# A change to a kernel

A Trainium2 kernel in raw Bass. Each change is traced through the code before it is run; then its result is given, and at the end why.

## The inputs

From the reference program:

~~~python
D_MODEL = 1024
BATCH = 1
SEQ = 512
DEPTH = 1
CHUNK = 64
Q_BLOCK = 128
MEM_LEN = 256
SB_HEADS = 8
SB_HEAD_DIM = 64
SB_W = SB_HEADS * SB_HEAD_DIM
RET_HEADS = 8
RET_QK_DIM = 64
RET_V_DIM = 128
RET_QK_W = RET_HEADS * RET_QK_DIM
RET_V_W = RET_HEADS * RET_V_DIM
ROPE_BASE = 10000.0
IN_SPLITS = (SB_W, SB_W, SB_W, RET_QK_W, RET_QK_W, RET_V_W, RET_V_W, D_MODEL, D_MODEL)
IN_W = sum(IN_SPLITS)
X_HEADS = 4
X_HEAD_DIM = D_MODEL // X_HEADS
N_EXPERTS = 32
TOP_K = 4
D_FF = D_MODEL
SWIGLU_LIMIT = 7.0
SWIGLU_ALPHA = 1.702
EXPERT_BLOCK = 128
NORM_EPS = 1e-5
kernel_name = "hybrid_stickbreak_retention_xattn_moe"
_drawn_inputs = setup_inputs
def setup_inputs(seed: int = 0) -> dict:
    key = jax.random.key(seed)
    ks = jax.random.split(key, 20)
    f32 = jnp.float32
    def w(k, shape, fan_in):
        return jax.random.normal(k, shape, f32) * fan_in ** -0.5
    def gain(k, shape):
        return 1.0 + 0.02 * jax.random.normal(k, shape, f32)
    L = DEPTH
    return {
        "x": jax.random.normal(ks[0], (BATCH, SEQ, D_MODEL), f32),
        "mem": jax.random.normal(ks[1], (BATCH, MEM_LEN, D_MODEL), f32),
        "g_mix": gain(ks[2], (L, D_MODEL)),
        "w_in": w(ks[3], (L, D_MODEL, IN_W), D_MODEL),
        "w_sb_o": w(ks[4], (L, SB_W, D_MODEL), SB_W),
        "w_ret_o": w(ks[5], (L, RET_V_W, D_MODEL), RET_V_W),
        "w_mix_out": w(ks[6], (L, D_MODEL, D_MODEL), D_MODEL),
        "g_xattn": gain(ks[7], (L, D_MODEL)),
        "g_mem": gain(ks[8], (L, D_MODEL)),
        "w_cq": w(ks[9], (L, D_MODEL, D_MODEL), D_MODEL),
        "w_ckv": w(ks[10], (L, D_MODEL, 2 * D_MODEL), D_MODEL),
        "w_co": w(ks[11], (L, D_MODEL, D_MODEL), D_MODEL),
        "g_moe": gain(ks[12], (L, D_MODEL)),
        "w_router": w(ks[13], (L, D_MODEL, N_EXPERTS), D_MODEL),
        "b_router": 0.01 * jax.random.normal(ks[14], (L, N_EXPERTS), f32),
        "w_exp_in": w(ks[15], (L, N_EXPERTS, D_MODEL, 2 * D_FF), D_MODEL),
        "b_exp_in": 0.01 * jax.random.normal(ks[16], (L, N_EXPERTS, 2 * D_FF), f32),
        "w_exp_out": w(ks[17], (L, N_EXPERTS, D_FF, D_MODEL), D_FF),
        "b_exp_out": 0.01 * jax.random.normal(ks[18], (L, N_EXPERTS, D_MODEL), f32),
        "g_final": gain(ks[19], (D_MODEL,)),
    }
def setup_inputs(seed=0):
    import zlib
    import numpy as np
    out = dict(_drawn_inputs(seed))
    spreads = {}
    factors = {'g_xattn': 3.022,
     'g_mem': 4.384,
     'b_exp_in': 37.054,
     'b_exp_out': 42.805,
     'g_final': 8.027,
     'g_moe': 5.034,
     'b_router': 7.202}
    for name, (base, spread) in spreads.items():
        noise = np.random.default_rng([zlib.crc32(name.encode()), seed]).standard_normal(out[name].shape)
        drawn = base * np.exp(spread * noise) if base else spread * noise
        out[name] = __import__('jax').numpy.asarray(drawn.astype(out[name].dtype))
    for name, factor in factors.items():
        out[name] = (out[name] * factor).astype(out[name].dtype)
    return out
~~~

## The kernel

This version passes the check below. Parts that the changes do not touch are left out, as marked.

~~~python
from contextlib import ExitStack
import numpy as np
import concourse.bass as bass
from concourse import mybir
ALU = mybir.AluOpType
# ... lines 6 to 11 stand in the diff
T = 512
TT = T // P
D = 1024
KT = D // P
# ... lines 16 to 20 left out
NE = 32
TOPK = 4
# ... lines 23 to 26 left out
BC = 3 * D // 2
# ... lines 28 to 30 left out
RAWE = 6
CH = 2048
PC = CH // 2
SPL = 6
AHEAD = 5
EC = 12
EP = 2 * EC
POOL = (9, 14, 18, 20, 22)
# ... lines 39 to 56 left out
        self.out0 = prev.get(self.owner, 0)
def lay_slabs():
    slabs, chunk, tile, outs = {}, 0, 0, {"act": 0, "dve": 0}
# ... lines 60 to 68 left out
        slabs[s.name] = s
# ... lines 70 to 90 left out
def layer_kernel(nc, x, mem, g_mix, w_in, w_sb_o, w_ret_o, w_mix_out, g_xattn, g_mem, w_cq, w_ckv, w_co,
                 g_moe, w_router, b_router, w_exp_in, b_exp_in, w_exp_out, b_exp_out, g_final,
                 c_mats, c_rot, c_dec, out):
    slabs, DENSE, outs_total = lay_slabs()
    assert DENSE % RAW == 0 and EC % RAWE == 0 and EP % SPL == 0
    DP = 2 * DENSE
    y_main = nc.dram_tensor("y_main", [NE * P, D], F32, kind="Internal").ap()
    y_over = nc.dram_tensor("y_over", [(NC - NE) * P, D], F32, kind="Internal").ap()
    with ExitStack() as ctx:
        def sb(name, shape, dt=F32):
            return ctx.enter_context(nc.sbuf_tensor(name, shape, dt))
        def sem(name):
            return ctx.enter_context(nc.semaphore(name))
# ... lines 104 to 111 left out
        bias = sb("bias", [P, BC], F32R)
        ident = sb("ident", [P, P])[:, :]
        small = sb("small", [P, 92])
        work = sb("work", [P, 15360])
        ps = ctx.enter_context(nc.psum_tensor("ps", [P, 8, 512], F32))
        gmix_c, gxat_c, gmem_c = (small[:, 8 * n:8 * n + 8] for n in range(3))
        ss, rstd = small[:, 24:28], small[:, 28:32]
# ... lines 119 to 122 left out
        xmax = small[:, 72:76]
# ... lines 124 to 126 left out
        def w_(a, n):
            return work[:, a:a + n]
        def view(a, tiles, n):
            return w_(a, tiles * n).rearrange("p (t n) -> p t n", t=tiles)
# ... lines 131 to 141 left out
        scores = view(12800, 2, 1280)
        m_sb, m_ret = view(0, KT, T), view(4096, KT, T)
        res = view(8192, TT, D)
        xs2 = view(0, TT, D)
        q_x, k_x, v_x = view(0, KT, T), view(4096, KT, M), view(6144, MT, D)
        mem_nat = view(12288, MT, D)
        prob = view(12288, 4, M)
# ... lines 149 to 159 stand in the diff
                        ("rk", 16), ("jj", 16), ("jm", 16), ("rowf", 16), ("rowi", 16), ("rowj", 16), ("gate2", 16), ("oh", 512), ("sel", 128),
                        ("rank", 128), ("slot", 128), ("cnt", 32), ("slots", 512), ("brt", 32), ("tabi", 16), ("nov", 1)):
            names[name] = w_(at, n)
            at += n
        assert at <= 15360
        w_rt = view(6144, KT, NE)
# ... lines 166 to 170 left out
        oh = names["oh"].rearrange("p (t k e) -> p t k e", t=TT, k=TOPK)
        oh2 = w_(6656, 512).rearrange("p (t k e) -> p t k e", t=TT, k=TOPK)
        sel = names["sel"].rearrange("p (t e) -> p t e", t=TT)
        rank = names["rank"].rearrange("p (t e) -> p t e", t=TT)
        slot = names["slot"].rearrange("p (t e) -> p t e", t=TT)
        slots = names["slots"].rearrange("p (t c) -> p t c", t=TT)
# ... lines 177 to 179 left out
        ov_eq = work[0:1, 4608:4608 + 16 * 96].rearrange("p (i c) -> p i c", i=16)
        ov_tab = work[0:1, 6400:6416]
        x_h = op2[:, 0:2048].rearrange("p (t b n) -> p t b n", t=KT, b=2)
        x_l = op2[:, 2048:4096].rearrange("p (t b n) -> p t b n", t=KT, b=2)
        glu, sig, lin = (w_(512 * n, 512) for n in range(3))
        pick = acts[:, 0:1024].rearrange("p (t b n) -> p t b n", t=TT, b=2)
        a_h, a_l = (acts[:, 1024 * n:1024 * n + 1024].rearrange("p (h t n) -> p h t n", h=2, t=4) for n in (1, 2))
        y_sb = w_(3072, D)
        raw_more = view(4096, 2, CH)
        def wait_lo(eng, i, p):
            mine = sum(q <= p for q in POOL)
            if p in POOL:
                eng.wait_ge(w_lo_pool, i * len(POOL) + mine)
            else:
                eng.wait_ge(w_lo, i * (EP - len(POOL)) + (DP + p + 1 - mine))
        def raw_e(c):
            return raw[:, c % RAWE, :] if c % RAWE < RAW else raw_more[:, c % RAWE - RAW, :]
        y_rows = view(0, 4, D)
        g_fin_b = w_(5120, D)
        o_sb = view(6144, 2, D)
        op_h = oph[:, :].rearrange("p (t n) -> p t n", t=KT)
        op_l = opl[:, :].rearrange("p (t n) -> p t n", t=KT)
# ... lines 202 to 207 left out
        w_landed = [sem(f"w_landed{n}") for n in range(RAWE)]
        w_hi, w_lo, w_lo_pool, w_used = sem("w_hi"), sem("w_lo"), sem("w_lo_pool"), sem("w_used")
        in_x, in_mats, in_cols, in_rot, in_mem, in_res = (
            sem(n) for n in ("in_x", "in_mats", "in_cols", "in_rot", "in_mem", "in_res"))
        in_dec = [sem("in_dec0"), sem("in_dec1")]
        in_moe, in_bias, in_gfin = sem("in_moe"), sem("in_bias"), sem("in_gfin")
        act_chain, dve_chain = sem("act_chain"), sem("dve_chain")
        tile_done = sem("tile_done")
        tile_out = {"act": sem("tile_out_act"), "dve": sem("tile_out_dve")}
        tr_done, op_hi, op_lo = sem("tr_done"), sem("op_hi"), sem("op_lo")
        z_done, soft_raw, soft_done, zc_done, wexp_done, wts_done, o_done, o_hi, o_lo = (
            sem(n) for n in ("z_done", "soft_raw", "soft_done", "zc_done", "wexp_done", "wts_done", "o_done", "o_hi", "o_lo"))
        ln_done = sem("ln_done")
        rot_done, rot_out = sem("rot_done"), sem("rot_out")
        sc_done, sc_out, ro_done, ro_out = (sem(n) for n in ("sc_done", "sc_out", "ro_done", "ro_out"))
        rs_var, rs_sqrt = sem("rs_var"), sem("rs_sqrt")
# ... lines 224 to 231 stand in the diff
            sem(n) for n in ("gath", "x_out", "glu_step", "sig_done", "gs_done", "at_done", "a_hi", "a_lo"))
        y_evac, y_stored = sem("y_evac"), sem("y_stored")
        pool_turn = sem("pool_turn")
        zero_ready, over_stored, over_used = (sem(n) for n in ("zero_ready", "over_stored", "over_used"))
        row_in = [sem(f"row_in{n}") for n in range(4)]
        over_in = [sem(f"over_in{n}") for n in range(4)]
        row_used, f_out = sem("row_used"), sem("f_out")
        stored = [sem("stored0"), sem("stored1")]
        def dense_source(g):
            for s in slabs.values():
                if s.chunk0 <= g < s.chunk0 + s.chunks:
                    break
            half, name = g - s.chunk0, s.name
# ... lines 245 to 262 left out
        class Chain:
# ... lines 264 to 268 left out
            def wait(self):
                self.eng.wait_ge(self.s, self.n)
# ... lines 271 to 283 left out
        def cross_lo(dve, hd):
            for dt in range(2):
                k = 2 * hd + dt
                dve.wait_ge(op_hi, 5 * KT + k + 1)
                nc.vector.tensor_tensor(op_l[:, k, :], ps[:, 6 + dt, :], op_h[:, k, :], ALU.subtract).then_inc(op_lo, 1)
        def head_out(pe, h):
# ... lines 290 to 292 left out
            for kb in range(4):
                n = T - P * kb
                ins = nc.tensor.matmul(ps[:, 6 + h % 2, kb * P:T], v_sb[:, kb, (h // 2) * P:(h // 2 + 1) * P],
                                       wts[:, h % 2, OFF[kb]:OFF[kb] + n], start=(kb == 0), stop=(kb == 3),
                                       skip_group_check=True)
# ... lines 298 to 310 left out
        def _(sp):
            sp.dma_start(x_nat, x[0].rearrange("(t p) d -> p t d", p=P)).then_inc(in_x, 16)
            for g in range(DENSE):
                if g >= RAW:
                    sp.wait_ge(w_lo, 2 * (g - RAW + 1))
                sp.dma_start(raw[:, g % RAW, :].rearrange("p (a n) -> p a n", a=4),
                             dense_source(g)).then_inc(w_landed[g % RAW], 16)
            def load_expert(i, e, first=False):
                for c, (src, pat, a) in enumerate(expert_sources(e)):
                    if not first or c >= RAWE:
                        b, p = (i, 2 * (c - RAWE)) if c >= RAWE else (i - 1, 2 * (c - RAWE) + EP)
                        wait_lo(sp, b, p)
                        wait_lo(sp, b, p + 1)
                    elif c < RAW:
                        sp.wait_ge(w_lo, DP + 2 * (c - RAW + 1))
                    elif c == RAW:
                        sp.wait_ge(route_done, 3)
                    sp.dma_start(raw_e(c).rearrange(pat, a=a), src).then_inc(w_landed[c % RAWE], 16)
            load_expert(0, 0, first=True)
            with sp.Fori(1, NE) as i:
                load_expert(i, i)
            n = sp.value_load(n_over, min_val=0, max_val=OVER)
# ... lines 333 to 337 left out
            for tt in range(TT):
                sp.wait_ge(f_out, tt + 1)
                sp.dma_start(out[0, tt * P:(tt + 1) * P, :], o_sb[:, tt % 2, :]).then_inc(stored[tt % 2], 16)
            sp.wait_ge(stored[0], 32)
            sp.wait_ge(stored[1], 32)
        @block.gpsimd
        def _(pool):
            pool.dma_start(ident, c_mats[0]).then_inc(in_mats, 16)
# ... lines 346 to 371 left out
                pool.dma_start(decay[:, h % 2, :], c_dec[h]).then_inc(in_dec[h % 2], 16)
            pool.wait_ge(tr_done, TR_RET)
            pool.dma_start(res, x[0].rearrange("(t p) d -> p t d", p=P)).then_inc(in_res, 16)
            pool.dma_start(mem_nat, mem[0].rearrange("(t p) d -> p t d", p=P)).then_inc(in_mem, 16)
# ... lines 376 to 396 stand in the diff
                        nc.gpsimd.tensor_scalar(pick[:, t, b, :], iota, cur[:, t, b:b + 1], None,
                                                ALU.is_equal).then_inc(pick_ready, 1)
            def choose_bias(i, c, first=False):
# ... lines 400 to 409 stand in the diff
            def split(i, p):
                pool.wait_ge(w_hi, i * EP + (DP + p + 1))
                s = (DP + p) % SPL
                nc.gpsimd.tensor_tensor(wl[:, s, :], raw_e(p // 2)[:, p % 2 * PC:(p % 2 + 1) * PC], wh[:, s, :],
                                        ALU.subtract).then_inc(w_lo_pool, 1)
# ... lines 415 to 435 left out
            with pool.If(n > 0):
# ... lines 437 to 445 left out
                pool.sem_inc(pool_turn, 1)
# ... lines 447 to 452 left out
                pool.wait_ge(over_used, TT * TOPK)
# ... lines 454 to 462 left out
        def _(act):
            chain = Chain(act, act_chain)
            def split(g):
                slot = g % SPL
                c = g // 2
                if g % 2 == 0:
                    act.wait_ge(w_landed[c % RAW], 16 * (c // RAW + 1))
# ... lines 470 to 479 stand in the diff
                    if t < s.tiles - 1:
                        act.wait_ge(tile_done, s.tile0 + t + 1)
                    else:
                        act.wait_ge(w_used, 2 * (s.chunk0 + s.chunks))
                    f(t).then_inc(tile_out["act"], 1)
            def norm_stats(xv, tiles, acc, rs, sq0, inv_n):
                for t in range(tiles):
                    if t:
                        act.wait_ge(n_sq, sq0 + t)
                    nc.scalar.activation(ps[:, 6:8, :].rearrange("p a n -> p (a n)"), xv[:, t, :], ACT.Square,
                                         accum_out=acc[:, t:t + 1]).then_inc(n_sq, 1)
                act.wait_ge(n_inv, inv_n)
                nc.scalar.activation(rs, rs, ACT.Sqrt).then_inc(n_sqrt, 1)
            def operand_hi(dst, n0, tiles, cols, gain=None, first_tr=0):
                for k in range(tiles):
                    act.wait_ge(tr_done, first_tr + k + 1)
                    src = ps[:, 4 + k % 4, 0:cols]
                    nc.scalar.activation(dst[:, k, :], src, ACT.Copy,
                                         scale=1.0 if gain is None else gain[:, k:k + 1]).then_inc(op_hi, 1)
# ... lines 499 to 562 left out
            act.wait_ge(tile_out["dve"], MERGED)
            act.wait_ge(w_used, 2 * slabs["ro1"].chunk0 + 4)
            for k in range(KT):
                nc.scalar.activation(op_h[:, k, :], m_sb[:, k, :], ACT.Copy).then_inc(op_hi, 1)
# ... lines 567 to 571 left out
            act.wait_ge(tile_out["dve"], MIXED)
# ... lines 573 to 582 left out
            for n in range(2):
                def into(t, n=n):
                    return nc.scalar.activation(q_x[:, 4 * n + t, :], ps[:, t, :], ACT.Copy, scale=XD ** -0.5)
                take(f"cq{n}", into)
            for u in range(XH * TT):
                act.wait_ge(xs_max, u + 1)
                nc.scalar.activation(prob[:, u % 4, :], ps[:, u % 4, 0:M], ACT.Exp, bias=xmax[:, u % 4:u % 4 + 1],
                                     accum_out=xsum[:, u % 4:u % 4 + 1]).then_inc(xs_exp, 1)
                if u % TT == 3 and u > TT:
# ... lines 592 to 613 stand in the diff
                                           accum_out=names["gsum"][:, t:t + 1])
                ins.then_inc(gate_exp, 1)
            act.preload_act_table_set("sigmoid_and_others")
            def esplit(i, p):
                c = p // 2
                if p % 2 == 0:
                    landed = (EC // RAWE) * 16
                    before_ = (DENSE // RAW * 16 if c % RAWE < RAW else 0) + (c // RAWE + 1) * 16
                    act.wait_ge(w_landed[c % RAWE], i * landed + before_)
                act.wait_ge(w_used, i * EP + (DP + p - SPL + 1))
                nc.scalar.activation(wh[:, (DP + p) % SPL, :], raw_e(c)[:, p % 2 * PC:(p % 2 + 1) * PC], ACT.Copy).then_inc(w_hi, 1)
            def x_evac(m, u):
                act.wait_ge(gath, m * 8 + (u + 1))
                dst = (x_h, x_l)[u % 2][:, u - u % 2:u - u % 2 + 2, :, :].rearrange("p t b n -> p (t b n)")
                nc.scalar.activation(dst, ps[:, u % 4, :], ACT.Copy).then_inc(x_out, 1)
            def y_take(i):
                for n in range(2):
                    nc.scalar.activation(y_sb[:, n * 512:(n + 1) * 512], ps[:, 4 + n, :], ACT.Copy).then_inc(y_evac, 1)
# ... lines 632 to 635 left out
            def expert(i, m, b=0, later=False, first=False, last=False, alone=False):
# ... lines 637 to 641 left out
                for p in range(EP):
# ... lines 643 to 652 left out
                    if p == 5 or p == 13:
                        half = p // 8
# ... lines 655 to 693 left out
            for t in range(TT):
                act.wait_ge(row_used, 4 * t + 4)
                nc.scalar.activation(ps[:, 6:8, :].rearrange("p a n -> p (a n)"), res[:, t, :], ACT.Square,
                                     accum_out=ss[:, t:t + 1]).then_inc(n_sq, 1)
# ... lines 698 to 700 left out
        def _(dve):
            chain = Chain(dve, dve_chain)
            def split(g):
                dve.wait_ge(w_hi, g + 1)
                slot = g % SPL
                nc.vector.tensor_tensor(wl[:, slot, :], raw[:, g // 2 % RAW, g % 2 * PC:(g % 2 + 1) * PC], wh[:, slot, :], ALU.subtract).then_inc(w_lo, 1)
            def take(name, f):
                s = slabs[name]
                for c in range(2 * s.chunks):
                    split(2 * s.chunk0 + c + AHEAD)
                if s.owner != "dve":
                    return
                for t in range(s.tiles):
                    if t < s.tiles - 1:
                        dve.wait_ge(tile_done, s.tile0 + t + 1)
                    else:
                        dve.wait_ge(w_used, 2 * (s.chunk0 + s.chunks))
                    f(t).then_inc(tile_out["dve"], 1)
# ... lines 719 to 842 left out
            for u in range(XH * TT + 2):
# ... lines 844 to 849 left out
                if 1 <= u <= XH * TT:
# ... lines 851 to 853 left out
                    chain.wait()
                    nc.vector.tensor_scalar(prob[:, v % 4, :], prob[:, v % 4, :], xrec[:, v % 4:v % 4 + 1], None,
                                            ALU.mult).then_inc(xs_prob, 1)
# ... lines 857 to 865 left out
                        cross_lo(dve, hd - 1)
            cross_lo(dve, XH - 1)
            for n in range(2):
                def add_res(t, n=n):
# ... lines 870 to 894 stand in the diff
            chain.wait()
            nc.vector.tensor_scalar(names["nmax"].rearrange("p (t o) -> p t o", o=1), top[:, :, 0:1], -1.0, None,
                                    ALU.mult).then_inc(route_done, 1)
            for t in range(TT):
                chain(nc.vector.max_index(topi[:, t, :], top[:, t, :], logit[:, t, :]))
            chain.wait()
            chain(nc.vector.tensor_copy(idxf, topi[:, :, 0:TOPK]))
            chain.wait()
# ... lines 903 to 924 stand in the diff
            chain(nc.vector.tensor_scalar(jm, rk, float(P), None, ALU.is_lt))
            chain(nc.vector.tensor_scalar(rowf, rk, float(P - 1), None, ALU.min))
            chain.wait()
            chain(nc.vector.tensor_tensor(g2, g16, jj, ALU.mult))
            chain(nc.vector.scalar_tensor_tensor(rowf, names["idxf"], float(P), rowf, ALU.mult, ALU.add))
            chain.wait()
            chain(nc.vector.tensor_copy(rowi, rowf))
            chain(nc.vector.tensor_tensor(g16, g16, jm, ALU.mult))
            chain.wait()
            chain(nc.vector.scalar_tensor_tensor(rowf, names["idxf"], float(P), rk, ALU.mult, ALU.add))
            for j in (2, 3):
                chain(nc.vector.scalar_tensor_tensor(jj, rk, float(P * j), jj, ALU.is_ge, ALU.add))
                chain.wait()
            chain(nc.vector.scalar_tensor_tensor(rowf, jj, float(NE * P - P), rowf, ALU.mult, ALU.add))
            chain.wait()
            chain(nc.vector.tensor_scalar(rowf, rowf, float(-NE * P), 0.0, ALU.add, ALU.max))
            chain.wait()
            nc.vector.tensor_copy(rowj, rowf).then_inc(route_done, 1)
            cnt = names["cnt"]
            for j in range(3):
                chain(nc.vector.tensor_scalar(ov_ex[:, j * NE:(j + 1) * NE], cnt[0:1, :], float(P * (j + 1)), None, ALU.is_gt))
            chain.wait()
            chain(nc.vector.tensor_tensor_scan(ov_pos, ov_ex, ov_ex, 0.0, ALU.add, ALU.bypass))
            chain(nc.vector.tensor_tensor(ov_c, iota[0:1, 0:96], ov_ex, ALU.mult))
            chain.wait()
            chain(nc.vector.tensor_scalar(ov_tab, iota[0:1, 0:16], 1.0, None, ALU.add))
            chain.wait()
            chain(nc.vector.tensor_tensor(ov_eq, ov_pos.unsqueeze(1).to_broadcast([1, 16, 96]),
                                          ov_tab.unsqueeze(2).to_broadcast([1, 16, 96]), ALU.is_equal))
            chain.wait()
            chain(nc.vector.tensor_tensor(ov_eq, ov_eq, ov_c.unsqueeze(1).to_broadcast([1, 16, 96]), ALU.mult))
            chain.wait()
# ... lines 957 to 967 left out
            def expert(i, last=False, alone=False):
# ... lines 969 to 971 left out
                for p in range(EP):
                    if p + AHEAD < EP or not (last or alone):
                        esplit(i, p + AHEAD)
                    if p in (4, 12):
                        half = p // 8
# ... lines 977 to 979 left out
                    if p in (8, 16):
                        half = p // 8 - 1
# ... lines 982 to 987 left out
                        dve.wait_ge(gs_done, i * 2 + (half + 1))
                        nc.vector.scalar_tensor_tensor(v, v, 1.0, sig, ALU.add, ALU.mult).then_inc(glu_step, 1)
# ... lines 990 to 993 left out
            def act_lo(i, half):
                dve.wait_ge(a_hi, i * 2 + (half + 1))
                nc.vector.tensor_tensor(a_l[:, half, :, :], ps[:, 6 + half, :].rearrange("p (a n) -> p a n", a=4),
                                        a_h[:, half, :, :], ALU.subtract).then_inc(a_lo, 1)
# ... lines 998 to 1001 left out
            with dve.If(n > 0):
# ... lines 1003 to 1005 left out
                for u in range(TT * TOPK):
# ... lines 1007 to 1009 left out
                    nc.vector.scalar_tensor_tensor(res[:, u // TOPK, :], y_rows[:, u % 4, :], g2[:, u:u + 1],
                                                   res[:, u // TOPK, :], ALU.mult, ALU.add).then_inc(over_used, 1)
                dve.wait_ge(over_used, TT * TOPK)
            for t in range(TT):
                for k in range(TOPK):
                    u = TOPK * t + k
                    dve.wait_ge(row_in[u % 4], 16 * (u // 4 + 1))
                    if k:
# ... lines 1018 to 1024 stand in the diff
                dve.wait_ge(n_sqrt, 5 + t)
                dve.wait_ge(in_gfin, 16)
                if t >= 2:
                    dve.wait_ge(stored[t % 2], 16 * (t // 2))
                nc.vector.scalar_tensor_tensor(o_sb[:, t % 2, :], res[:, t, :], rstd[:, t:t + 1], g_fin_b,
                                               ALU.mult, ALU.mult).then_inc(f_out, 1)
        @block.tensor
        def _(pe):
            def three(o, a_hi_, a_lo_, b_hi_, b_lo_, start, stop):
# ... lines 1034 to 1040 stand in the diff
                    pe.wait_ge(w_lo, g + 1)
                    w_h, w_l = (v[:, g % SPL, :].rearrange("p (a n) -> p a n", a=2) for v in (wh, wl))
                    for t in range(s.tiles):
                        if c == 0 and s.bank_free[t]:
                            owner, count = s.bank_free[t]
                            pe.wait_ge(tile_out[owner], count)
                        for a in range(2):
                            k = 2 * c + a
                            if ready and t == 0:
                                pe.wait_ge(ready[0], ready[1] + k + 1)
                            first, last = k == 0, k == 4 * s.chunks - 1
                            o = ps[:, t, 0:s.cols]
                            cut = slice(t * P, (t + 1) * P)
                            if s.kind == "T":
                                ins = three(o, w_h[:, a, cut], w_l[:, a, cut], oh_[:, k, :], ol_[:, k, :], first, last)
                            else:
                                ins = three(o, oh_[:, k, cut], ol_[:, k, cut], w_h[:, a, :], w_l[:, a, :], first, last)
                        if t == s.tiles - 1:
# ... lines 1059 to 1064 stand in the diff
                        pe.wait_ge(op_lo, n0 + k - 3)
                    for t in range(tiles):
                        ins = nc.tensor.transpose(ps[:, 4 + k % 4, t * P:(t + 1) * P], src[:, t, k * P:(k + 1) * P], ident)
                    ins.then_inc(tr_done, 1)
# ... lines 1069 to 1075 left out
            pe.wait_ge(tile_out["act"], 12)
            for step in range(len(units) + 5):
# ... lines 1078 to 1085 left out
                if 3 <= step < len(units) + 3:
# ... lines 1087 to 1089 left out
                    for b in range(3, kb - 1, -1):
                        n = T - P * b
                        ins = nc.tensor.matmul(ps[:, u % 6, P * (b - kb):P * (b - kb) + n], neg_from if b == kb else neg_ones,
                                               soft[:, h % 2, OFF[b]:OFF[b] + n], start=False, stop=True,
                                               skip_group_check=True)
# ... lines 1095 to 1151 left out
            pe.wait_ge(tile_out["act"], outs_total["act"])
            for u in range(XH * TT + 5):
# ... lines 1154 to 1161 left out
                if 2 <= u < XH * TT + 2:
# ... lines 1163 to 1165 left out
                        pe.wait_ge(xt_out, v - 1)
                    for m in range(MT):
                        ins = nc.tensor.transpose(ps[:, 4 + v % 2, m * P:(m + 1) * P], prob[:, v % 4, m * P:(m + 1) * P], ident)
                    ins.then_inc(xt_done, 1)
# ... lines 1170 to 1202 stand in the diff
                for a in range(2):
                    k = u - u % 2 + a
                    for t in range(TT):
                        ins = nc.tensor.matmul(ps[:, u % 4, a * 256:(a + 1) * 256], src[:, t, k * P:(k + 1) * P],
# ... lines 1207 to 1213 stand in the diff
                    gather(m, u)
            def expert(i, m, b=0, following=False, first=False):
                for p in range(16):
                    q = p // 4
# ... lines 1218 to 1240 left out
                for f in range(KT):
# ... lines 1242 to 1248 left out
                        ins = three(ps[:, 4 + n, :], a_h[:, f // 4, f % 4, :], a_l[:, f // 4, f % 4, :], wh[:, s, cut], wl[:, s, cut],
                                    False, f == KT - 1)
                    ins.then_inc(w_used, 1)
                    if f == 2:
# ... lines 1253 to 1259 stand in the diff
            def turn(i, half):
                pe.wait_ge(glu_step, i * 6 + (3 * half + 3))
                for a in range(4):
                    ins = nc.tensor.transpose(ps[:, 6 + half, a * P:(a + 1) * P], lin[:, a * P:(a + 1) * P], ident)
# ... lines 1264 to 1270 stand in the diff
            with pe.Fori(1, NE // 2 - 1) as m:
                expert(m * 2, m)
# ... lines 1273 to 1286 stand in the diff
MIXED = _S["mo1"].out0 + 4
GATED = _S["gr1"].out0 + 4
_INS = ["x", "mem", "g_mix", "w_in", "w_sb_o", "w_ret_o", "w_mix_out", "g_xattn", "g_mem", "w_cq", "w_ckv", "w_co",
        "g_moe", "w_router", "b_router", "w_exp_in", "b_exp_in", "w_exp_out", "b_exp_out", "g_final"]
# ... lines 1291 to 1304 left out
~~~

## The check

Each version is built for the chip and then run in the instruction-level simulator with its race detector on. The run must end, and the outputs must be finite and agree with the reference within bounds. A version can fail by a data race, a semaphore race, a deadlock, NaN or inf, wrong values, a read of memory that it has not written, or a refusal by the build. The simulator fills memory that was never written with NaN and refuses most reads of bytes that still belong to an earlier tile.

## Change 1, to the kernel above

~~~diff
--- before.py
+++ after.py
@@ -6,6 +6,7 @@
 ACT = mybir.ActivationFunctionType
 F32 = mybir.dt.float32
 F32R = mybir.dt.float32r
+BF16 = mybir.dt.bfloat16
 U32 = mybir.dt.uint32
 AX = mybir.AxisListType
 P = 128
@@ -149,11 +150,17 @@
         prob_t = view(13312, 2, MT * T)
         h_nat = view(0, TT, D)
         bias_f = w_(4096, BC)
-        h_t = view(4096, 2, D)
+        h_t = view(4096, 4, T)
         g_moe_b = w_(7168, D)
         mats2 = view(12288, 4, P)
         before, ones, iota, exp_rows = (mats2[:, n, :] for n in range(4))
         logit = view(12800, TT, NE)
+        before_b, ones_b = (w_(15104 + 64 * n, 64).bitcast(BF16) for n in range(2))
+        sel_b = w_(15232, 64).bitcast(BF16).rearrange("p (t e) -> p t e", t=TT)
+        g_moe_c = small[:, 0:8]
+        logit_t = work[0:NE, 6656:7168]
+        square = view(0, 8, 512)
+        ss_more = xmax
         at = 12928
         names = {}
         for name, n in (("top", 32), ("topi", 32), ("idxf", 16), ("gate", 16), ("gsum", 4), ("grec", 4), ("nmax", 4),
@@ -224,8 +231,10 @@
         n_sq, n_inv, n_sqrt, n_xs = (sem(n) for n in ("n_sq", "n_inv", "n_sqrt", "n_xs"))
         xs_done, xs_max, xs_exp, xs_prob, xt_done, xt_out, xo_done = (
             sem(n) for n in ("xs_done", "xs_max", "xs_exp", "xs_prob", "xt_done", "xt_out", "xo_done"))
-        ht_done, ht_out, lg_done, gate_exp, rank_in, rank_done, route_done = (
-            sem(n) for n in ("ht_done", "ht_out", "lg_done", "gate_exp", "rank_in", "rank_done", "route_done"))
+        ht_done, ht_out, lg_half, lgt_done, lgt_out, lg_done, gate_exp, rank_in, rank_done, route_done = (
+            sem(n) for n in ("ht_done", "ht_out", "lg_half", "lgt_done", "lgt_out", "lg_done", "gate_exp", "rank_in",
+                             "rank_done", "route_done"))
+        in_rt, rt_ready, pick0_ready = sem("in_rt"), sem("rt_ready"), sem("pick0_ready")
         nat_ready, nat_hi, nat_lo, b_hi, b_lo = (sem(n) for n in ("nat_ready", "nat_hi", "nat_lo", "b_hi", "b_lo"))
         cur_ready, pick_ready, bsel_ready, bsel_used = (sem(n) for n in ("cur_ready", "pick_ready", "bsel_ready", "bsel_used"))
         gath, x_out, glu_step, sig_done, gs_done, at_done, a_hi, a_lo = (
@@ -376,21 +385,27 @@
             pool.wait_ge(xo_done, 2 * XH)
             pool.dma_start(mats2, c_mats[4:8].rearrange("c p n -> p c n")).then_inc(in_moe, 16)
             pool.dma_start(names["brt"], b_router[0].partition_broadcast(P)).then_inc(in_moe, 16)
-            pool.dma_start(w_rt, w_router[0].rearrange("(k p) e -> p k e", p=P)).then_inc(in_moe, 16)
+            pool.dma_start(w_rt, w_router[0].rearrange("(k p) e -> p k e", p=P)).then_inc(in_rt, 16)
+            with nc.allow_non_contiguous_dma(reason="a gain for each channel"):
+                pool.dma_start(g_moe_c, g_moe[0].rearrange("(k p) -> p k", p=P)).then_inc(in_rt, 16)
             pool.dma_start(g_moe_b, g_moe[0].partition_broadcast(P)).then_inc(in_moe, 16)
             for r in range(2):
                 rows, more = slice(NE * r, NE * r + NE), slice(64 + NE * r, 64 + NE * r + NE)
                 pool.dma_start(bias_f[rows, :], b_exp_in[0, :, 0:BC]).then_inc(in_bias, 16)
                 pool.dma_start(bias_f[more, 0:2 * D - BC], b_exp_in[0, :, BC:2 * D]).then_inc(in_bias, 16)
                 pool.dma_start(bias_f[more, 2 * D - BC:BC], b_exp_out[0]).then_inc(in_bias, 16)
-            def choose_rows(m, first=False, c=None):
-                if not first:
-                    pool.wait_ge(gath, m * 8)
+            pool.wait_ge(in_rt, 32)
+            nc.gpsimd.tensor_tensor(w_rt, w_rt, g_moe_c.unsqueeze(2).to_broadcast([P, KT, NE]), ALU.mult).then_inc(rt_ready, 1)
+            pool.wait_ge(in_moe, 48)
+            nc.gpsimd.tensor_copy(before_b, before).then_inc(rt_ready, 1)
+            nc.gpsimd.tensor_copy(ones_b, ones).then_inc(rt_ready, 1)
+            def choose_rows(m, c=None):
+                pool.wait_ge(gath, m * 8)
                 if c is None:
                     nc.gpsimd.tensor_copy(cur, slots[:, :, bass.ds(m * 2, 2)]).then_inc(cur_ready, 1)
                 else:
                     nc.gpsimd.tensor_copy(cur, slots[:, :, bass.ds(c, 1)].to_broadcast([P, TT, 2])).then_inc(cur_ready, 1)
-                pool.wait_ge(cur_ready, m + 1)
+                pool.wait_ge(cur_ready, m)
                 pool.sem_inc(pool_turn, 1)
                 for t in range(TT):
                     for b in range(2):
@@ -400,10 +415,8 @@
                 if not first:
                     pool.wait_ge(bsel_used, i)
                 nc.gpsimd.tensor_copy(bsel[:, :], exp_rows[:, bass.ds(c, 1)].to_broadcast([P, P])).then_inc(bsel_ready, 1)
-            pool.wait_ge(in_moe, 64)
+            choose_bias(0, 0, first=True)
             pool.wait_ge(route_done, 3)
-            choose_rows(0, first=True)
-            choose_bias(0, 0, first=True)
             def gate_sigmoid(i, half):
                 pool.wait_ge(sig_done, i * 2 + (half + 1))
                 nc.gpsimd.tensor_tensor(sig, glu, sig, ALU.mult).then_inc(gs_done, 1)
@@ -470,10 +483,12 @@
                 if g >= SPL:
                     act.wait_ge(w_used, g - SPL + 1)
                 nc.scalar.activation(wh[:, slot, :], raw[:, c % RAW, g % 2 * PC:(g % 2 + 1) * PC], ACT.Copy).then_inc(w_hi, 1)
-            def take(name, f):
+            def take(name, f, meanwhile={}):
                 s = slabs[name]
                 for c in range(2 * s.chunks):
                     split(2 * s.chunk0 + c + AHEAD)
+                    if c in meanwhile:
+                        meanwhile[c]()
                 if s.owner != "act":
                     return
                 for t in range(s.tiles):
@@ -592,22 +607,42 @@
                     cross_hi(act, u // TT - 1)
             cross_hi(act, XH - 1)
             take("co0", None)
-            take("co1", None)
-            act.wait_ge(tile_out["dve"], outs_total["dve"])
-            norm_stats(res, TT, ss, rstd, 10, 4)
             act.wait_ge(in_bias, 96)
             nc.scalar.activation(bias[:, :], bias_f, ACT.Copy).then_inc(b_hi, 1)
-            for t in range(TT):
+            act.preload_act_table_set("sqrt_and_others")
+            def squares(half):
+                acc = (ss, ss_more)[half]
+                for t in range(TT):
+                    act.wait_ge(tile_out["dve"], slabs[f"co{half}"].out0 + t + 1)
+                    nc.scalar.activation(square[:, 4 * half + t, :], res[:, t, half * 512:(half + 1) * 512], ACT.Square,
+                                         accum_out=acc[:, t:t + 1]).then_inc(n_sq, 1)
+            def router_tile(k):
+                act.wait_ge(ht_done, k + 1)
+                if k == 4:
+                    act.wait_ge(lg_half, 1)
+                nc.scalar.activation(h_t[:, k % 4, :], ps[:, ROUTER_BANK[k], :], ACT.Copy).then_inc(ht_out, 1)
+            def first_tiles():
+                act.wait_ge(b_lo, 2)
+                for k in range(4):
+                    router_tile(k)
+            take("co1", None, {1: lambda: squares(0), 2: first_tiles})
+            squares(1)
+            act.wait_ge(n_inv, 4)
+            nc.scalar.activation(rstd, rstd, ACT.Sqrt).then_inc(n_sqrt, 1)
+            act.preload_act_table_set("natural_log_exp_and_others")
+            def row_hi(t):
                 act.wait_ge(nat_ready, t + 1)
                 nc.scalar.activation(hn_h[:, t, :], h_nat[:, t, :], ACT.Copy).then_inc(nat_hi, 1)
-            for t in range(TT):
-                act.wait_ge(ht_done, t + 1)
-                if t == 0:
-                    act.wait_ge(b_lo, 2)
-                if t >= 2:
-                    act.wait_ge(lg_done, t - 1)
-                nc.scalar.activation(h_t[:, t % 2, :], ps[:, 4 + 2 * (t % 2):6 + 2 * (t % 2), :].rearrange("p a n -> p (a n)"),
-                                     ACT.Copy).then_inc(ht_out, 1)
+            router_tile(4)
+            router_tile(5)
+            row_hi(0)
+            router_tile(6)
+            router_tile(7)
+            row_hi(1)
+            act.wait_ge(lgt_done, 1)
+            nc.scalar.activation(logit_t, ps[0:NE, 4, :], ACT.Copy).then_inc(lgt_out, 1)
+            row_hi(2)
+            row_hi(3)
             act.wait_ge(route_done, 1)
             for t in range(TT):
                 ins = nc.scalar.activation(gate[:, t, :], top[:, t, 0:TOPK], ACT.Exp, bias=names["nmax"][:, t:t + 1],
@@ -870,25 +905,31 @@
                     v = res[:, t, n * 512:(n + 1) * 512]
                     return nc.vector.tensor_tensor(v, ps[:, t, :], v, ALU.add)
                 take(f"co{n}", add_res)
-            dve.wait_ge(n_sq, 14)
+                if n == 0:
+                    dve.wait_ge(b_hi, 1)
+                    for r in (NE, 64 + NE):
+                        nc.vector.tensor_tensor(bias[r:r + NE, :], bias_f[r:r + NE, :], bias[r:r + NE, :].bitcast(F32),
+                                                ALU.subtract).then_inc(b_lo, 1)
+            dve.wait_ge(n_sq, 18)
+            chain(nc.vector.tensor_tensor(ss, ss, ss_more, ALU.add))
+            chain.wait()
             chain(nc.vector.tensor_scalar(rstd, ss, 1.0 / D, EPS, ALU.mult, ALU.add))
             chain.wait()
             nc.vector.reciprocal(rstd, rstd).then_inc(n_inv, 1)
             dve.wait_ge(n_sqrt, 4)
-            dve.wait_ge(in_moe, 64)
+            dve.wait_ge(in_moe, 48)
             for t in range(TT):
                 nc.vector.scalar_tensor_tensor(h_nat[:, t, :], res[:, t, :], rstd[:, t:t + 1], g_moe_b,
                                                ALU.mult, ALU.mult).then_inc(nat_ready, 1)
-            dve.wait_ge(b_hi, 1)
-            for r in (NE, 64 + NE):
-                nc.vector.tensor_tensor(bias[r:r + NE, :], bias_f[r:r + NE, :], bias[r:r + NE, :].bitcast(F32),
-                                        ALU.subtract).then_inc(b_lo, 1)
-            for t in range(TT):
+            def row_lo(t):
                 dve.wait_ge(nat_hi, t + 1)
                 nc.vector.tensor_tensor(hn_l[:, t, :], h_nat[:, t, :], hn_h[:, t, :], ALU.subtract).then_inc(nat_lo, 1)
+            row_lo(0)
+            row_lo(1)
+            dve.wait_ge(lg_done, 1)
             for t in range(TT):
-                dve.wait_ge(lg_done, t + 1)
-                chain(nc.vector.tensor_tensor(logit[:, t, :], ps[:, t, 0:NE], names["brt"], ALU.add))
+                chain(nc.vector.scalar_tensor_tensor(logit[:, t, :], ps[:, 1, t * NE:(t + 1) * NE], rstd[:, t:t + 1],
+                                                     names["brt"], ALU.mult, ALU.add))
             chain.wait()
             for t in range(TT):
                 chain(nc.vector.max(top[:, t, :], logit[:, t, :]))
@@ -903,22 +944,34 @@
             iota_b = iota[:, 0:NE].unsqueeze(1).unsqueeze(1).to_broadcast([P, TT, TOPK, NE])
             chain(nc.vector.tensor_tensor(oh, iota_b, idxf.unsqueeze(3).to_broadcast([P, TT, TOPK, NE]), ALU.is_equal))
             chain.wait()
-            nc.vector.tensor_reduce(sel, oh.rearrange("p t k e -> p t e k"), AX.X, ALU.add).then_inc(rank_in, 1)
+            chain(nc.vector.tensor_reduce(sel, oh.rearrange("p t k e -> p t e k"), AX.X, ALU.add))
+            chain.wait()
+            dve.wait_ge(rt_ready, 3)
+            nc.vector.tensor_copy(sel_b, sel).then_inc(rank_in, 1)
+            row_lo(2)
+            row_lo(3)
+            dve.wait_ge(rank_done, 1)
+            rank_ps = ps[:, 2, 0:TT * NE].rearrange("p (t e) -> p t e", t=TT)
+            chain(nc.vector.scalar_tensor_tensor(slot, rank_ps, 1.0, sel, ALU.add, ALU.mult))
+            chain.wait()
+            for j in range(4):
+                chain(nc.vector.tensor_scalar(slots[:, :, j * NE:(j + 1) * NE], slot, -1.0 - P * j, None, ALU.add))
+            chain.wait()
+            for t in range(TT):
+                for b in range(2):
+                    nc.vector.tensor_scalar(pick[:, t, b, :], iota, slots[:, t, b:b + 1], None,
+                                            ALU.is_equal).then_inc(pick0_ready, 1)
+            chain(nc.vector.tensor_copy(rank, rank_ps))
+            chain(nc.vector.tensor_copy(names["cnt"], ps[:, 3, 0:NE]))
+            chain.wait()
+            chain(nc.vector.tensor_tensor(oh2, oh, rank.unsqueeze(2).to_broadcast([P, TT, TOPK, NE]), ALU.mult))
+            chain.wait()
+            rk = names["rk"]
+            chain(nc.vector.tensor_reduce(rk.rearrange("p (t k) -> p t k", t=TT), oh2, AX.X, ALU.add))
             dve.wait_ge(gate_exp, 4)
             chain(nc.vector.reciprocal(names["grec"], names["gsum"]))
             chain.wait()
             chain(nc.vector.tensor_tensor(gate, gate, names["grec"].unsqueeze(2).to_broadcast([P, TT, TOPK]), ALU.mult))
-            dve.wait_ge(rank_done, 1)
-            chain(nc.vector.tensor_copy(rank, ps[:, 2, 0:TT * NE].rearrange("p (t e) -> p t e", t=TT)))
-            chain(nc.vector.tensor_copy(names["cnt"], ps[:, 3, 0:NE]))
-            chain.wait()
-            chain(nc.vector.tensor_tensor(oh2, oh, rank.unsqueeze(2).to_broadcast([P, TT, TOPK, NE]), ALU.mult))
-            chain(nc.vector.scalar_tensor_tensor(slot, rank, 1.0, sel, ALU.add, ALU.mult))
-            chain.wait()
-            rk = names["rk"]
-            chain(nc.vector.tensor_reduce(rk.rearrange("p (t k) -> p t k", t=TT), oh2, AX.X, ALU.add))
-            for j in range(4):
-                chain(nc.vector.tensor_scalar(slots[:, :, j * NE:(j + 1) * NE], slot, -1.0 - P * j, None, ALU.add))
             chain.wait()
             jj, jm, rowf, g16, g2 = names["jj"], names["jm"], names["rowf"], names["gate"], names["gate2"]
             chain(nc.vector.tensor_scalar(jj, rk, float(P), None, ALU.is_ge))
@@ -1018,7 +1071,7 @@
                         dve.wait_ge(row_used, u)
                     nc.vector.scalar_tensor_tensor(res[:, t, :], y_rows[:, u % 4, :], gate[:, t, k:k + 1], res[:, t, :],
                                                    ALU.mult, ALU.add).then_inc(row_used, 1)
-                dve.wait_ge(n_sq, 15 + t)
+                dve.wait_ge(n_sq, 19 + t)
                 chain(nc.vector.tensor_scalar(rstd[:, t:t + 1], ss[:, t:t + 1], 1.0 / D, EPS, ALU.mult, ALU.add))
                 chain.wait()
                 nc.vector.reciprocal(rstd[:, t:t + 1], rstd[:, t:t + 1]).then_inc(n_inv, 1)
@@ -1034,7 +1087,7 @@
                 nc.tensor.matmul(o, a_hi_, b_hi_, start=start, stop=False)
                 nc.tensor.matmul(o, a_hi_, b_lo_, start=False, stop=False)
                 return nc.tensor.matmul(o, a_lo_, b_hi_, start=False, stop=stop)
-            def project(name, oh_, ol_, ready=None):
+            def project(name, oh_, ol_, ready=None, meanwhile={}):
                 s = slabs[name]
                 for c in range(2 * s.chunks):
                     g = 2 * s.chunk0 + c
@@ -1059,6 +1112,8 @@
                             ins.then_inc(w_used, 1)
                         elif c == 2 * s.chunks - 1:
                             ins.then_inc(tile_done, 1)
+                    if c in meanwhile:
+                        meanwhile[c]()
             def transposes(src, tiles, n0):
                 for k in range(KT):
                     if n0 + k >= 4:
@@ -1170,33 +1225,37 @@
                 if u >= 8 and u % TT == 0:
                     cross_out(pe, u // TT - 2)
             project("co0", op_h, op_l, (op_lo, 5 * KT))
-            project("co1", op_h, op_l)
-            pe.wait_ge(tile_out["dve"], outs_total["dve"])
-            pe.wait_ge(in_moe, 64)
-            pe.wait_ge(n_sqrt, 4)
-            for t in range(TT + 1):
-                if t < TT:
-                    pe.wait_ge(nat_ready, t + 1)
-                    if t >= 2:
-                        pe.wait_ge(ht_out, t - 1)
-                    for k in range(KT):
-                        ins = nc.tensor.transpose(ps[:, 4 + 2 * (t % 2) + k // 4, (k % 4) * P:(k % 4 + 1) * P],
-                                                  h_nat[:, t, k * P:(k + 1) * P], ident)
-                    ins.then_inc(ht_done, 1)
-                if t >= 1:
-                    v = t - 1
-                    pe.wait_ge(ht_out, v + 1)
-                    for k in range(KT):
-                        ins = nc.tensor.matmul(ps[:, v, 0:NE], h_t[:, v % 2, k * P:(k + 1) * P], w_rt[:, k, :],
-                                               start=(k == 0), stop=(k == KT - 1))
-                    ins.then_inc(lg_done, 1)
+            def router_transposes(half):
+                for t in range(TT):
+                    pe.wait_ge(tile_out["dve"], slabs[f"co{half}"].out0 + t + 1)
+                    for k in range(4 * half, 4 * half + 4):
+                        ins = nc.tensor.transpose(ps[:, ROUTER_BANK[k], t * P:(t + 1) * P], res[:, t, k * P:(k + 1) * P], ident)
+                        if t == TT - 1:
+                            ins.then_inc(ht_done, 1)
+            def router_product(half):
+                if half == 0:
+                    pe.wait_ge(rt_ready, 1)
+                    pe.wait_ge(ht_out, 4)
+                for k in range(4 * half, 4 * half + 4):
+                    if half == 1:
+                        pe.wait_ge(ht_out, k + 1)
+                    ins = nc.tensor.matmul(ps[0:NE, 4, :], w_rt[:, k, :], h_t[:, k % 4, :], start=(k == 0),
+                                           stop=(k == KT - 1), skip_group_check=True)
+                ins.then_inc((lg_half, lgt_done)[half], 1)
+            project("co1", op_h, op_l, meanwhile={1: lambda: router_transposes(0), 2: lambda: router_product(0)})
+            router_transposes(1)
+            router_product(1)
+            pe.wait_ge(lgt_out, 1)
+            for t in range(TT):
+                ins = nc.tensor.transpose(ps[:, 1, t * NE:(t + 1) * NE], logit_t[:, t * P:(t + 1) * P], ident[0:NE, 0:NE])
+            ins.then_inc(lg_done, 1)
             pe.wait_ge(rank_in, 1)
             for t in range(TT):
                 for b in range(t + 1):
-                    nc.tensor.matmul(ps[:, 2, t * NE:(t + 1) * NE], before if b == t else ones, sel[:, b, :],
+                    nc.tensor.matmul(ps[:, 2, t * NE:(t + 1) * NE], before_b if b == t else ones_b, sel_b[:, b, :],
                                      start=(b == 0), stop=(b == t))
             for b in range(TT):
-                ins = nc.tensor.matmul(ps[:, 3, 0:NE], ones, sel[:, b, :], start=(b == 0), stop=(b == TT - 1))
+                ins = nc.tensor.matmul(ps[:, 3, 0:NE], ones_b, sel_b[:, b, :], start=(b == 0), stop=(b == TT - 1))
             ins.then_inc(rank_done, 1)
             def gather(m, u):
                 src = (hn_h, hn_l)[u % 2]
@@ -1207,7 +1266,6 @@
                                                pick[:, t, :, :].rearrange("p b n -> p (b n)"), start=(t == 0), stop=(t == TT - 1))
                 ins.then_inc(gath, 1)
             def gather_alone(m):
-                pe.wait_ge(pick_ready, m * 8 + 8)
                 for u in range(8):
                     if u >= 4:
                         pe.wait_ge(x_out, m * 8 + (u - 3))
@@ -1253,7 +1311,7 @@
                         turn(i, 1)
                     if following:
                         if f == 0:
-                            pe.wait_ge(pick_ready, m * 8 + 16)
+                            pe.wait_ge(pick_ready, m * 8 + 8)
                         if f >= 4:
                             pe.wait_ge(x_out, m * 8 + (f + 5))
                         gather(m + 1, f)
@@ -1264,7 +1322,7 @@
                 ins.then_inc(at_done, 1)
             pe.wait_ge(nat_lo, TT)
             pe.wait_ge(b_lo, 2)
-            pe.wait_ge(route_done, 3)
+            pe.wait_ge(pick0_ready, 8)
             gather_alone(0)
             expert(0, 0, first=True)
             expert(1, 0, b=1, following=True)
@@ -1273,14 +1331,17 @@
                 expert(m * 2 + 1, m, b=1, following=True)
             expert(NE - 2, NE // 2 - 1)
             expert(NE - 1, NE // 2 - 1, b=1)
+            pe.wait_ge(route_done, 3)
             n = pe.value_load(n_over, min_val=0, max_val=OVER)
             with pe.If(n > 0):
                 with pe.Fori(0, OVER) as j:
                     with pe.If(j < n):
+                        pe.wait_ge(pick_ready, j * 8 + NE * 4)
                         gather_alone(j + NE // 2)
                         expert(j + NE, j + NE // 2)
 OFF = {3: 0, 2: 128, 1: 384, 0: 768}
 OFFA = {0: 0, 1: 512, 2: 896, 3: 1152}
+ROUTER_BANK = (4, 5, 6, 7, 5, 6, 7, 0)
 TR_RET = 2 * KT
 _S, _N, _O = lay_slabs()
 MERGED = _S["ro1"].out0 + 4
~~~

### Trace

1. The diff, hunk by hunk.
- BF16 is added.
- Layout: `h_t` becomes 4 slots of 512 at 4096..6144. `before_b` and `ones_b` go to 15104..15232 and `sel_b` to 15232..15296. `g_moe_c` is small 0:8, `logit_t` is 6656..7168 on 32 partitions, `square` is 0..4096, and `ss_more` is `xmax`.
- Semaphores: `lg_half`, `lgt_done`, `lgt_out`, `in_rt`, `rt_ready` and `pick0_ready` are new.
- Pool: the `w_router` load moves to `in_rt`, the gain is folded into `w_rt`, bf16 copies are made, and `choose_rows(0)` goes.
- ACT: `take` gains `meanwhile`. Squares go to SBUF, and the router tiles and `row_hi` are interleaved.
- DVE: the bias low part comes earlier. Logits are scaled by `rstd`. The first picks are made here, and rank and count copies come after them. Final `n_sq` waits become 19+t.
- PE: the router runs on transposed `res` through `ROUTER_BANK`. Ranks use bf16. The gather starts on `pick0_ready`, and `route_done` 3 moves to before `value_load`.

2. Does the new layout collide? The `names` sizes sum to 1709, so 12928 + 1709 = 14637, below 15104. `sel_b` ends at 15296 of 15360, and 64 fp32 words hold 128 bf16, which is 4 × 32. The new bf16 tiles overlap no named tile in use.

3. `h_t` covers `bias_f` (4096..5632). `first_tiles` opens with `act.wait_ge(b_lo, 2)`, and both DVE subtractions read `bias_f` before those increments. The ACT copy that also reads it precedes on `b_hi`. The overlay is ordered.

4. Can co1 deadlock? With 8 k-tiles and two per piece, c runs 0..3, so keys 1 and 2 exist. Let G = 2*chunk0 of co1. After co0, both splitters have prepared pieces up to G+4.
- ACT issues G+5 and G+6, then `squares(0)`, which waits only for DVE's co0 outputs.
- PE at c=1 transposes half 0 after the same outputs; `ht_done` reaches 4.
- ACT at c=2 splits G+7, needing `w_used` G+2, which PE gives at c=1. It then needs `b_lo` 2, which DVE gives after co0 and `b_hi`; `b_hi` comes before `take("co1")` on ACT.
- PE at c=2 raises `w_used` to G+3 before `router_product(0)` waits for `ht_out` 4.
- ACT at c=3 needs G+3. No cycle appears.

5. Router banks (4,5,6,7,5,6,7,0). The first half overwrites banks 6 and 7, last read by `cross_lo`; co0 waited on `(op_lo, 5 * KT)` for every k, and its outputs are waited for here. Product 0 starts in bank 4 after `ht_out` 4, when tile 0 has been copied. The second half reuses 5..7 after that same PE wait. Bank 0 for k=7 is written after `co1.out0 + 1`, when DVE has evacuated tile 0. `h_t` slot 0 is overwritten only after `lg_half`. These reuses have waits.

6. Later router order. ACT does squares, sqrt, tiles 4 and 5, `row_hi(0)`, tiles 6 and 7, `row_hi(1)`, then the logit copy. DVE does `n_inv`, `h_nat`, `row_lo(0)`, `row_lo(1)`, then waits `lg_done`. PE needs `ht_out` 8, then `lgt_out`. Each producer precedes its waiter, so the chain runs through. `square` is overwritten by `h_nat` only after `n_sq` 18 (10 + 8) and `n_sqrt` 4.

7. Values and operands. The logits become rstd·(res·g·W) + b, the same formula. The stationary operand is [128,32], the output [32,512], and the back transpose uses `ident[0:NE, 0:NE]`. Ranks multiply one-hot sums, exact in bf16, into fp32 PSUM. `rt_ready` 3 precedes `sel_b` and so `rank_in`; DVE's wait covers `before_b` and `ones_b`.

8. Removal of `choose_rows(0)`. The first remaining call has m=1: `cur_ready` becomes 1 and the wait is 1. PE's gather of m+1 waits `m * 8 + 8`: 8 for m=0. The overflow path waits `j * 8 + 128`; calls 1..16 give 128 at j=0. The counts agree. No printed line waits on `pool_turn`.

9. The early start of the gather drops `pe.wait_ge(route_done, 3)`. That wait also ordered PE after all DVE reads of the router's PSUM. Which of those reads now come after `pick0_ready`? DVE issues:
`nc.vector.tensor_scalar(pick[:, t, b, :], ...).then_inc(pick0_ready, 1)` eight times, and after them
`chain(nc.vector.tensor_copy(rank, rank_ps))` reading bank 2, and
`chain(nc.vector.tensor_copy(names["cnt"], ps[:, 3, 0:NE]))` reading bank 3.

10. PE side: `nat_lo` 4, `b_lo` 2, `pick0_ready` 8, then `gather_alone(0)`. The values: `nat_lo` 4 comes from `row_lo(3)`, before `rank_done` is even waited for. `pick0_ready` 8 is the eighth pick, before both copies. In `gather_alone`, u=0 writes bank 0, u=1 bank 1, u=2 bank 2, u=3 bank 3; the wait on `x_out` starts only at `if u >= 4`. The removed `pick_ready` wait stood here too. `gather` itself has no wait, only matmuls into `ps[:, u % 4, a * 256:(a + 1) * 256]`.

11. Could another semaphore order PE's u=2 after the rank copy? The copies increment only `dve_chain`, through `chain`, and PE waits on nothing raised after them before u=2 or u=3. So u=2 writes columns 0..255 of bank 2, over the rank columns 0..127, with DVE's copy unordered. Likewise u=3 covers columns 0..31 of bank 3, the counts. Sixteen matmuls of u=0 and u=1 probably outlast two short copies, but that is timing, not an order. The Trainium skill's page on PSUM says the chip does not arbitrate two engines on one bank and quadrant, and that software must guard by bank with semaphores.

12. The first reader, `slot` from `rank_ps`, is safe: it feeds `slots` through chain waits and thus the picks. Bank 1's logits are read before `route_done` 1 and so before the picks. Bank 0 is covered by `ht_out` 8. Only banks 2 and 3 are exposed.

13. Remaining places: the SP load into `raw_more` still waits `route_done` 3, so `oh2` and the overflow tables there are kept. PE's `n_over` load has its own `route_done` 3. The final `n_sq` of 19+t follows 18. `n_inv` and `n_sqrt` keep their counts.

14. Forecast: no deadlock and no arithmetic fault was found. The fault is the unguarded reuse of banks 2 and 3 by the first gather against the rank and count copies. It is missing on every schedule, although the usual timing would leave the values right. The race detector should report it first.

Verdict before the run: it fails with a data race (chance of passing: 10 in 100).

### Result

The version failed with a data race.

~~~text
PsumBankConflict: PSUM bank conflict (core 0): PE WRITE(ps) and the earlier DVE READ(ps) both use PSUM bank 2, partitions 0-31, and nothing orders them: the earlier instruction is DVE instruction #585 and engine PE is only synchronized with DVE instructions through #584.
Prior Instruction I-4068 : DVE TensorCopy out=[dt.float32@work_set+13788:[[15360, 128], [1, 128]]] in=[dt.float32@ps_set+1024:[[4096, 128], [1, 128]]]  update:S[dve_chain]++1
Current Instruction I-7949 :  PE Matmult out=[dt.float32@ps_set+1024:[[4096, 128], [1, 256]]] in=[dt.float32r@acts_set:[[3072, 128], [1, 256]], dt.float32r@oph_set+256:[[4096, 128], [1, 128]]] start_tensor_calc=True stop_tensor_calc=False tile_size=(128, 128) tile_position=(0, 0) 
~~~

## Trying a fix

Steps 9 to 11 found this fault. The prior instruction, I-4068, is DVE #585, `chain(nc.vector.tensor_copy(rank, rank_ps))`, reading bank 2. PE I-7949 writes 256 columns there from `oph_set`, the u=2 gather, synchronized only through #584, the last pick. Both copies, bank 3's `cnt` included, must precede the signal.

~~~diff
--- before.py
+++ after.py
@@ -957,4 +957,6 @@
             for j in range(4):
                 chain(nc.vector.tensor_scalar(slots[:, :, j * NE:(j + 1) * NE], slot, -1.0 - P * j, None, ALU.add))
+            chain(nc.vector.tensor_copy(rank, rank_ps))
+            chain(nc.vector.tensor_copy(names["cnt"], ps[:, 3, 0:NE]))
             chain.wait()
             for t in range(TT):
@@ -962,7 +964,4 @@
                     nc.vector.tensor_scalar(pick[:, t, b, :], iota, slots[:, t, b:b + 1], None,
                                             ALU.is_equal).then_inc(pick0_ready, 1)
-            chain(nc.vector.tensor_copy(rank, rank_ps))
-            chain(nc.vector.tensor_copy(names["cnt"], ps[:, 3, 0:NE]))
-            chain.wait()
             chain(nc.vector.tensor_tensor(oh2, oh, rank.unsqueeze(2).to_broadcast([P, TT, TOPK, NE]), ALU.mult))
             chain.wait()
~~~

The copies complete before the `chain` wait in front of the picks, so `pick0_ready` 8 covers every DVE read of banks 2 and 3. The same wait still precedes `oh2`, and no semaphore total or buffer changes. The early gather still starts before `route_done` 3. The remaining risk is a second fault hidden by the first. Chance of passing: 80 in 100.

The patched version passed the check.

The pass bears out the new order of the bank 2 copy; it does not show bank 3's copy at fault alone. The patch cures the fault, though it was not run on a chip. It gives up issuing the picks ahead of the two copies. "must precede the signal" is too strong: a separate semaphore raised after both copies, with a PE wait before u=2, would also serve.

## Why change 1 failed

The rule comes from the message and from the Trainium skill's PSUM page: the chip does not arbitrate two engines on one bank and quadrant, and software must guard by bank and quadrant. A late copy would read gather data or collide on a chip; whether it comes late depends on timing. Before the change, `pe.wait_ge(route_done, 3)` protected these banks: DVE issued the copies before its second increment of `route_done`, `nc.vector.tensor_copy(rowj, rowf).then_inc(route_done, 1)`. The third increment stands in left-out lines.

The trace in hindsight. The forecast was right. Steps 9 to 11 decided it, and they hold.

Recounted: the `names` total of 1709, `n_sq` 18 as 10 + 8, `pick_ready` 128 at j=0 as sixteen calls of eight, and sixteen matmuls for u=0 and u=1 all hold.

The failing run settles bank 2. Bank 3 has the same missing order in the code, but the message does not name it; the patched version moves that copy too. Step 13's count of three for `route_done` rests partly on left-out lines, and the pass showed no fault there. Step 11's remark on which side takes longer is a guess.

To carry over. When a consumer on another engine is released by an earlier semaphore than before, list every access to the banks it will overwrite that the old wait covered, and check that each one is completed before the new increment, or before another increment that the consumer waits for ahead of its write.
